# A change to a kernel

A Trainium2 kernel in raw Bass for eight cores. Each change is traced through the code before it is run; then its result is given, and at the end why.

## The inputs

From the reference program:

~~~python
D_MODEL = 1024
BATCH = 32
SEQ = 256
DEPTH = 2
DEC_BATCH = 4
DEC_SEQ = 1024
GRID_W = 64
W_MIX = D_MODEL
W_RET = 3 * D_MODEL // 8
H_RET = 6
DK_RET = W_RET // H_RET
DV_RET = W_RET // H_RET
W_SSD = 3 * D_MODEL // 8
P_SSD = 64
H_SSD = W_SSD // P_SSD
N_SSD = 128
G_SSD = 2
SSD_CONV = 4
CONV_CH = W_SSD + 2 * G_SSD * N_SSD
W_LRU = W_MIX - W_RET - W_SSD
LRU_BLOCKS = 4
LRU_BW = W_LRU // LRU_BLOCKS
LRU_CONV = 4
LRU_C = 8.0
D_FF = ((8 * D_MODEL // 3 + 127) // 128) * 128
FFN_CONV = 3
CHUNK = 64
ROPE_BASE = 10000.0
EPS = 1e-6
IN_DIM = 4 * W_RET + W_SSD + CONV_CH + H_SSD + 2 * W_LRU
F32 = jnp.float32
def setup_inputs(seed: int = 0) -> dict:
    key = jax.random.key(seed)
    ks = jax.random.split(key, 40)
    nrm = lambda k, shape, s: jax.random.normal(k, shape, F32) * s
    gain = lambda k, shape: 1.0 + nrm(k, shape, 0.02)
    g0 = 1.0 - 2.0 ** (-5.0 - jnp.arange(H_RET, dtype=F32))
    ret_base = jnp.log(g0) - jnp.log1p(-g0)
    dt0 = jnp.exp(jax.random.uniform(ks[16], (DEPTH, 2, H_SSD), F32, math.log(1e-3), math.log(1e-1)))
    u0 = jax.random.uniform(ks[26], (DEPTH, 2, W_LRU), F32, 0.9, 0.999)
    a0 = u0 ** (1.0 / LRU_C)
    return {
        "x_prompt": nrm(ks[0], (BATCH, SEQ, D_MODEL), 1.0),
        "x_sample": nrm(ks[1], (DEC_BATCH, DEC_SEQ, D_MODEL), 1.0),
        "c": nrm(ks[2], (DEC_BATCH, D_MODEL), 1.0),
        "c_ctx": nrm(ks[3], (D_MODEL,), 1.0),
        "state_ret": nrm(ks[4], (DEC_BATCH, DEPTH, 2, H_RET, DK_RET, DV_RET), 1.0),
        "state_ssd": nrm(ks[5], (DEC_BATCH, DEPTH, 2, H_SSD, N_SSD, P_SSD), 0.1),
        "state_lru": nrm(ks[6], (DEC_BATCH, DEPTH, 2, W_LRU), 0.5),
        "w_ada": nrm(ks[7], (DEPTH, D_MODEL, 6 * D_MODEL), 0.5 * D_MODEL ** -0.5),
        "b_ada": nrm(ks[8], (DEPTH, 6 * D_MODEL), 0.01),
        "norm1_g": gain(ks[9], (DEPTH, D_MODEL)),
        "norm2_g": gain(ks[10], (DEPTH, D_MODEL)),
        "w_in": nrm(ks[11], (DEPTH, D_MODEL, IN_DIM), D_MODEL ** -0.5),
        "ret_decay": ret_base + nrm(ks[12], (DEPTH, 2, H_RET), 0.1),
        "ret_norm_g": gain(ks[13], (DEPTH, W_RET)),
        "ssd_conv_w": nrm(ks[14], (DEPTH, SSD_CONV, CONV_CH), SSD_CONV ** -0.5),
        "ssd_conv_b": nrm(ks[15], (DEPTH, CONV_CH), 0.01),
        "ssd_dt_bias": dt0 + jnp.log(-jnp.expm1(-dt0)),
        "ssd_a_log": jnp.log(jax.random.uniform(ks[17], (DEPTH, 2, H_SSD), F32, 1.0, 16.0)),
        "ssd_d": gain(ks[18], (DEPTH, H_SSD)),
        "ssd_norm_g": gain(ks[19], (DEPTH, W_SSD)),
        "lru_conv_w": nrm(ks[20], (DEPTH, LRU_CONV, W_LRU), LRU_CONV ** -0.5),
        "lru_conv_b": nrm(ks[21], (DEPTH, W_LRU), 0.01),
        "lru_w_a": nrm(ks[22], (DEPTH, 2, LRU_BLOCKS, LRU_BW, LRU_BW), LRU_BW ** -0.5),
        "lru_b_a": nrm(ks[23], (DEPTH, 2, W_LRU), 0.01),
        "lru_w_x": nrm(ks[24], (DEPTH, 2, LRU_BLOCKS, LRU_BW, LRU_BW), LRU_BW ** -0.5),
        "lru_b_x": nrm(ks[25], (DEPTH, 2, W_LRU), 0.01),
        "lru_lambda": jnp.log(a0) - jnp.log1p(-a0),
        "w_out": nrm(ks[27], (DEPTH, W_MIX, D_MODEL), W_MIX ** -0.5),
        "ffn_w_up": nrm(ks[28], (DEPTH, D_MODEL, 2 * D_FF), D_MODEL ** -0.5),
        "ffn_conv_w": nrm(ks[29], (DEPTH, FFN_CONV, 2 * D_FF), FFN_CONV ** -0.5),
        "ffn_conv_b": nrm(ks[30], (DEPTH, 2 * D_FF), 0.01),
        "ffn_w_down": nrm(ks[31], (DEPTH, D_FF, D_MODEL), D_FF ** -0.5),
        "final_norm_g": gain(ks[32], (D_MODEL,)),
    }
~~~

## The kernel

This version passes the check below. Parts that the changes do not touch are left out, as marked.

~~~python
import numpy as np
from contextlib import ExitStack
import concourse.bass as bass
import concourse.mybir as mybir
from concourse.bass_utils import run_bass_kernel_spmd
F32 = mybir.dt.float32
BF16 = mybir.dt.bfloat16
AF = mybir.ActivationFunctionType
ALU = mybir.AluOpType
AX = mybir.AxisListType
D = 1024
L = 2
NSEG = 6
SEGT = 256
T = NSEG * SEGT
NT = T // 128
W_RET = 384
W_SSD = 384
N_SSD = 128
CONV_CH = 896
W_LRU = 256
D_FF = 2816
IN_DIM = 3334
EPS = 1e-6
EXTRA = 204768
GROUPS = ((0, 4), (4, 2))
PK_N1, PK_N2, PK_BADA, PK_RNG, PK_SNG = 0, 8, 16, 64, 67
PK_SCW, PK_SCB, PK_LCW, PK_LCB, PK_LBA, PK_LBX, PK_LLAM = 70, 98, 105, 113, 115, 119, 123
PK_FCW, PK_FCB, PK_RDEC, PK_DTB, PK_ALOG, PK_SSDD = 128, 260, 304, 322, 334, 346
NPK = 352
CT_P, CT_N, CT_I, CT_E, NCT = 0, 384, 768, 1280, 1284
def piece_list():
    pl = []
    for i in range(12):
        pl.append((("ada", i), "w_ada", i * 512, 512, D))
    for pi, nm in enumerate(("q", "k", "v", "g")):
        pl.append(((nm,), "w_in", pi * 384, 384, D))
    pl.append((("z",), "w_in", 1536, 384, D))
    pl.append((("dt",), "w_in", 2816, 6, D))
    pl.append((("xbc", 0), "w_in", 1920, 512, D))
    pl.append((("xbc", 1), "w_in", 2432, 384, D))
    pl.append((("lru",), "w_in", 2822, 512, D))
    for fc in range(8):
        pl.append((("out", fc), "w_out", fc * 128, 128, D))
    for pi in range(6):
        nfc = 4 if pi < 5 else 2
        pl.append((("upv", pi), "ffn_w_up", pi * 512, nfc * 128, D))
        pl.append((("upg", pi), "ffn_w_up", D_FF + pi * 512, nfc * 128, D))
    for fc in range(8):
        pl.append((("dn", fc), "ffn_w_down", fc * 128, 128, D_FF))
    return pl
def piece_offsets():
    offs, o = {}, 0
    for (name, srcn, col0, ncols, K) in piece_list():
        offs[name] = (o, K // 128, ncols)
        o += (K // 128) * ncols
    return offs, o
class Marks:
    def __init__(self, nc, stack, known):
        self.nc, self.stack, self.known = nc, stack, known
        self.sems, self.count, self.value = {}, {}, {}
    def sem(self, name):
        if name not in self.sems:
            self.sems[name] = self.stack.enter_context(self.nc.semaphore(name))
            self.count[name] = 0
        return self.sems[name]
    def tick(self, name, *key, by=1):
        sem = self.sem(name)
        self.count[name] += by
        assert (name, key) not in self.value, (name, key)
        self.value[name, key] = self.count[name]
        return sem, by
    def note(self, name, *key):
        self.sem(name)
        self.value[name, key] = self.count[name]
    def at(self, name, *key):
        return self.sem(name), (self.known[name, key] if self.known else 1)
class Lane:
    def __init__(self, e):
        self.e, self.met = e, {}
    def wait_ge(self, sem, value):
        if value > self.met.get(id(sem), 0):
            self.met[id(sem)] = value
            self.e.wait_ge(sem, value)
class Arena:
    def __init__(self, nc, base=16512, limit=229344):
        self.nc, self.base, self.top, self.limit, self.n, self.peak = nc, base, base, limit, 0, base
    def alloc(self, name, shape, dt):
        nbytes = int(np.prod(shape[1:])) * (4 if dt == F32 else 2)
        off = (self.top + 31) // 32 * 32
        assert off + nbytes <= self.limit, f"SBUF overflow allocating {name}: {off + nbytes}"
        self.top = off + nbytes
        self.peak = max(self.peak, self.top)
        self.n += 1
        return self.nc.alloc_sbuf_tensor_at(f"{name}_{self.n}", list(shape), dt, offset=off)
    def mark(self):
        return self.top
    def release(self, m):
        self.top = m
def bc(ap, shape):
    return ap.to_broadcast(list(shape))
class Obj:
    pass
def emit(known):
    nc = bass.Bass("TRN2", target_bir_lowering=False)
    din = lambda name, shape: nc.dram_tensor(name, list(shape), F32, kind="ExternalInput").ap()
    dout = lambda name, shape: nc.dram_tensor(name, list(shape), F32, kind="ExternalOutput").ap()
# ... lines 108 to 119 left out
    POFF, WTOT = piece_offsets()
# ... lines 121 to 125 left out
    with ExitStack() as st:
        M = Marks(nc, st, known)
        at, tick = M.at, M.tick
        AR = Arena(nc)
        pd = [st.enter_context(nc.psum_tensor(f"psd{i}", [128, 1024], F32)) for i in range(4)]
# ... lines 131 to 155 left out
        NSLOT = 3
        wbuf = [AR.alloc(f"wbuf{i}", [128, 4096], BF16) for i in range(NSLOT)]
        here = AR.mark()
        AR.release(EXTRA)
        wbuf += [AR.alloc(f"wbuf{NSLOT + i}", [128, 4096], BF16) for i in range(3)]
        AR.release(here)
        TRI = [cmat[:, 0, :], cmat[:, 1, :]]
        STRICT = [cmat[:, 2, :], cmat[:, 3, :]]
        ONESF = cmat[:, 4, :]
# ... lines 165 to 168 left out
        def layout(nseg):
            B = Obj()
# ... lines 171 to 180 left out
            R = Obj()
# ... lines 182 to 210 left out
            U = Obj()
# ... lines 212 to 219 left out
            U.lst = AR.alloc("lst", [128, nseg, 4], F32)
            B.lru = U
            AR.release(mixer)
            Z = Obj()
            Z.SZ = AR.alloc("SZtok", [128, nch, 384], BF16)
            Z.BCT = AR.alloc("BCT", [128, 4, ntok], BF16)
            Z.XS = AR.alloc("XStok", [128, nch, 384], BF16)
            Z.Bt = AR.alloc("Btok", [128, nch, 256], BF16)
            Z.dt = AR.alloc("dtT", [128, 2, nch, 6], F32)
            Z.la = AR.alloc("laT", [128, 2, nch, 6], F32)
            Z.sm = AR.alloc("smT", [128, 3, 2, nch, 6], F32)
            Z.dte = AR.alloc("dte", [128, 2, nch, 6], F32)
            Z.S0 = AR.alloc("S0s", [128, 2, 384], F32)
            proj = AR.mark()
            Z.ca = [AR.alloc(f"cacc{i}", [128, 2, 256], F32) for i in range(4)]
            Z.xsb = [AR.alloc(f"xsb{i}", [128, 512], BF16) for i in range(2)]
            AR.release(proj)
            Z.X = AR.alloc("X", [128, 2, 6, 128], F32)
            Z.W = [AR.alloc(f"Wd{i}", [128, 2, 384], F32) for i in range(2)]
            Z.Sm = AR.alloc("Sm", [128, 2, 2, 128], F32)
            Z.A = [AR.alloc(f"As{i}", [128, 2, 6, 128], BF16) for i in range(2)]
            Z.V = [AR.alloc(f"V{i}", [128, 2, 384], BF16) for i in range(2)]
            Z.S = [AR.alloc(f"Sst{i}", [128, 2, 384], F32) for i in range(3)]
            Z.Vs = [AR.alloc(f"Vss{i}", [128, 2, 384], BF16) for i in range(2)]
            Z.t = [AR.alloc(f"ti{i}", [128, 2, 384], F32) for i in range(1)]
            Z.un = [AR.alloc(f"unb{i}", [128, 384], BF16) for i in range(2)]
            Z.ss = AR.alloc("ss", [128, 2], F32)
            Z.jk = AR.alloc("junk", [128, 384], BF16)
            AR.release(top)
            Z.Sbf = AR.alloc("Sbfs", [128, nch, 2, 384], BF16)
            B.ssd = Z
            AR.release(top)
            B.h2T = AR.alloc("h2T", [128, 8, nseg, 258], BF16)
            B.actT = AR.alloc("actT", [128, 22, ntok], BF16)
            proj = AR.mark()
            B.n2 = (AR.alloc("sq", [128, 8, 512], BF16), AR.alloc("rstd2", [128, nseg // 2, 512], F32), AR.alloc("tmpx", [128, 4, 512], F32))
            AR.release(proj)
            B.uacc = [AR.alloc(f"uacc{i}", [128, 2, 256], F32) for i in range(8)]
            return B
        bufs = [layout(nseg) for (_, nseg) in GROUPS]
        AR.release(top)
        fin = (AR.alloc("sq", [128, 8, 512], BF16), AR.alloc("rstd", [128, 512], F32))
        yo = AR.alloc("yo", [128, 2, 512], F32)
        ADA = {(0, 0): dict(q=(4,), k=(5,), v=(6, 7), s=(8, 9, 10, 11)), (0, 1): dict(q=(0,), k=(1,), v=(2, 3), s=(4, 5)),
               (1, 0): dict(q=(6,), k=(7,), v=(8, 9), s=(10, 11)), (1, 1): dict(q=(), k=(), v=(), s=())}
        order = [(0, 0, ("ada", i)) for i in range(4)]
        for l in range(L):
            for g in range(2):
                la = 1 if (l, g) == (0, 1) else l
                for n in ("q", "k", "v", "g"):
                    order += [(l, g, (n,))] + [(la, 0, ("ada", i)) for i in ADA[l, g].get(n, ())]
                order += [(la, 0, ("ada", i)) for i in ADA[l, g]["s"]]
                order += [(l, g, (n,)) for n in ("lru", "dt", "z")]
                order += [(l, g, ("xbc", 0)), (l, g, ("xbc", 1))]
                order += [(l, g, ("out", fc)) for fc in range(8)]
                for pi in range(6):
                    order += [(l, g, ("upv", pi)), (l, g, ("upg", pi))]
                order += [(l, g, ("dn", fc)) for fc in range(8)]
        place = {k: i for i, k in enumerate(order)}
        slot_of, before = [], []
        free = {s: -1 for s in range(6)}
        for i, (l, g, name) in enumerate(order):
            wide = place[l, 0, ("out", 2)] <= i < (place[1, 0, ("q",)] if l == 0 else len(order))
            s = min((s for s in free if wide or s < NSLOT), key=lambda s: free[s])
            slot_of.append(s)
            before.append(free[s])
            free[s] = i
        USER = dict(ada="pe_ada", q="pe_rp", k="pe_rp", v="pe_rp", g="pe_rp", z="pe_sz", dt="pe_sdt", xbc="pe_sx",
                    lru="pe_lg", out="pe_out", upv="pe_up", upg="pe_up", dn="pe_dn")
        def wview(i):
            _, nk, ncols = POFF[order[i][2]]
            return bass.AP(wbuf[slot_of[i]], 0, [[4096, 128], [ncols, nk], [1, ncols]])
        def load_upto(q, e, l, g, name):
            for i in range(load_upto.n, place[l, g, name] + 1):
                pl, _, pname = order[i]
                s, j = slot_of[i], before[i]
                if j >= 0:
                    q.wait_ge(*at(USER[order[j][2][0]], "piece", j))
                if s >= NSLOT and (j < 0 or j < place[pl, 0, ("out", 0)]):
                    for other in ("pe", "act", "dve"):
                        q.wait_ge(*at(f"end_{other}", pl, 0, "ssdscan"))
                    for o in OUTS:
                        q.wait_ge(*at(o, "end", pl, 0, "ssdscan"))
                off, nk, ncols = POFF[pname]
                e.dma_start(out=wbuf[s][:, 0:nk * ncols], in_=wpk_d[pl][:, off:off + nk * ncols]).then_inc(*tick(f"w{s}", i, by=16))
            load_upto.n = max(load_upto.n, place[l, g, name] + 1)
        load_upto.n = 0
        OUTS = ["out_S0", "out_S1", "out_S2", "out_lru", "out_ret"]
        def stage_end(q, e, me, *k):
            if me != "sp":
                e.drain().then_inc(*tick(f"end_{me}", *k))
            for other in ("pe", "act", "dve", "pool"):
                if other != me:
                    q.wait_ge(*at(f"end_{other}", *k))
            for o in OUTS if k[-1] in ("retscan", "ssdscan", "lru") else ():
                if me == "sp":
                    M.note(o, "end", *k)
                q.wait_ge(*at(o, "end", *k))
        def pair(t):
            return t[:].rearrange("p (a b) -> p a b", a=2)
        def chunk(h, kc, c):
            return h[:, kc, c // 2, 1 + c % 2 * 128:129 + c % 2 * 128]
        both = [(l, g, seg0, nseg) for l in range(L) for g, (seg0, nseg) in enumerate(GROUPS)]
        def sp_ret(q, e, l, g, R, seg0, nseg):
            ntok = nseg * SEGT
            if g == 0:
                for d in range(2):
                    e.dma_start(out=R.S0[:, d, :], in_=s0ret_d[l, d]).then_inc(*tick("ld_s0", l, g, "ret", d, by=16))
                for i in range(2):
                    e.dma_start(out=R.rope[i][:], in_=rope_d[i, seg0 * SEGT:seg0 * SEGT + ntok, :].rearrange("(c p) f -> p c f", p=128)).then_inc(*tick("ld_rope", l, i, by=16))
            for n in range(nseg):
                q.wait_ge(*(at("dve_rS", l, n) if g == 0 else at("act_kv", l, g, n)))
                for d in range(2):
                    s = n if d == 0 or g == 1 else nseg - 1 - n
                    e.dma_start(out=oret_d[seg0 + s, l, d], in_=R.KVs[:, s, d, :]).then_inc(*tick("out_ret", l, g, n, d, by=16))
        def sp_program(e):
            q = Lane(e)
            for l in range(L):
                e.dma_start(out=pk[:, l, :], in_=pk_d[l]).then_inc(*tick("ld_c", "pk", l, by=16))
                e.dma_start(out=s0lru[:, l, :], in_=s0lru_d[l]).then_inc(*tick("ld_c", "s0", l, by=16))
            e.dma_start(out=pkf[:], in_=pkf_d).then_inc(*tick("ld_c", "pkf", by=16))
            e.dma_start(out=flags[:], in_=flags_d).then_inc(*tick("ld_c", "flags", by=16))
            for j in range(5):
                e.dma_start(out=cmat[:, j, :], in_=cmat_d[j]).then_inc(*tick("ld_c", "cmat", j, by=16))
            for kc in range(8):
                e.dma_start(out=cTf[:, kc, :], in_=cT_d[kc * 128:(kc + 1) * 128, :]).then_inc(*tick("ld_c", "cT", kc, by=16))
            e.dma_start(out=bufs[0].ctab[:], in_=ctab_d).then_inc(*tick("ld_tab", 0, by=16))
            for g, ts_ in ((0, slice(0, 1024)), (1, slice(1024, 1536))):
                for kc in range(8):
                    e.dma_start(out=xT[:, kc, ts_], in_=xT_d[kc * 128:(kc + 1) * 128, ts_]).then_inc(*tick(f"ld_x{g}", kc, by=16))
            stage_end(q, e, "sp", "setup")
            for l, g, seg0, nseg in both:
                B, nch = bufs[g], nseg * 2
                gt0, ntok = seg0 * SEGT, nseg * SEGT
                if g == 0 and l > 0:
                    e.dma_start(out=B.ctab[:], in_=ctab_d).then_inc(*tick("ld_tab", l, by=16))
                stage_end(q, e, "sp", l, g, "start")
                stage_end(q, e, "sp", l, g, "norm1")
                sp_ret(q, e, l, g, B.ret, seg0, nseg)
                stage_end(q, e, "sp", l, g, "retscan")
                q.wait_ge(*at("dve_lst", l, g))
                e.dma_start(out=olru_d[l, :, seg0:seg0 + nseg, :], in_=B.lru.lst[:]).then_inc(*tick("out_lru", l, g, by=16))
                stage_end(q, e, "sp", l, g, "lru")
                for d in range(2):
                    e.dma_start(out=B.ssd.S0[:, d, :], in_=s0ssd_d[l, d]).then_inc(*tick("ld_s0", l, g, "ssd", d, by=16))
                stage_end(q, e, "sp", l, g, "ssdproj")
# ... lines 366 to 378 left out
        def pe_piece(q, l, g, name):
            i = place[l, g, name]
            q.wait_ge(*at(f"w{slot_of[i]}", i))
            return wview(i), i
        def pe_norm(q, e, k, sq, ntb):
            for tb in range(ntb):
                for kc in range(8):
                    q.wait_ge(*at("act_sq", *k, tb, kc))
                    if kc == 0 and tb > 0:
                        q.wait_ge(*at("act_rstd", *k, tb - 1))
                    ins = e.matmul(out=ps[1][:, :], lhsT=onesb[:], rhs=sq[:, kc, :], start=(kc == 0), stop=(kc == 7))
                    ins.then_inc(*tick("pe_sumsq", *k, tb, kc))
        def pe_ret(q, e, l, g, R, hT, nseg):
            nch, ntb = nseg * 2, nseg // 2
            K = (l, g)
            def turn(i):
                src = R.qtmp[i % 4][:] if i < nch else R.Ktok[:, i - nch, :]
                q.wait_ge(*(at("dve_rope", *K, i) if g == 0 else at("act_rp", *K, i)))
                if i >= 2:
                    q.wait_ge(*at("act_rT", *K, i - 2))
                for fc in range(3):
                    ins = e.matmul(out=ps[5 + i % 2][:, fc * 128:(fc + 1) * 128], lhsT=src[:, fc * 128:(fc + 1) * 128], rhs=identb[:], start=True, stop=True)
                ins.then_inc(*tick("pe_rT", *K, i))
            for pi, nm in enumerate(("q", "k", "v")):
# ... lines 403 to 413 left out
                M.note("pe_rp", "piece", wi)
                for piece in ADA[l, g][nm] if nm != "v" else ():
                    pe_ada(q, e, 1 if (l, g) == (0, 1) else l, piece)
            q.wait_ge(*at("dve_vc", *K, nch - 1))
            q.wait_ge(*at("act_rT", *K, 2 * nch - 1))
            for n in range(nseg):
# ... lines 420 to 428 left out
                ins.then_inc(*tick("pe_rkv", *K, n))
            for piece in ADA[l, g]["v"]:
                pe_ada(q, e, 1 if (l, g) == (0, 1) else l, piece)
            wv, wi = pe_piece(q, l, g, ("g",))
# ... lines 433 to 442 left out
            def scores(x):
                tb, fc, s2, hp = x // 12, x // 4 % 3, x // 2 % 2, x % 2
                seg = slice((2 * tb + s2) * 256, (2 * tb + s2 + 1) * 256)
                if x >= 3:
                    q.wait_ge(*at("dve_rA", *K, x - 3))
                for jb in range(2):
                    c = 2 * (2 * tb + s2) + jb
                    ins = e.matmul(out=ps[x % 3][:, jb * 256:(jb + 1) * 256], lhsT=R.KTp[:, hp, fc, c * 128:(c + 1) * 128], rhs=R.QT[:, fc, seg], start=True, stop=True)
                ins.then_inc(*tick("pe_rsc", *K, x))
            def variance(y):
                q.wait_ge(*at("act_rsq", *K, y))
                if y > 0:
                    q.wait_ge(*at("act_rln", *K, y - 1))
                e.matmul(out=ps[5], lhsT=blk64[:], rhs=R.sq[y % 2][:], start=True, stop=True).then_inc(*tick("pe_rvar", *K, y))
            scores(0)
            for x in range(12 * ntb):
# ... lines 459 to 461 left out
                if x + 1 < 12 * ntb:
                    scores(x + 1)
                late = ADA[l, g]["s"]
                if x % 5 == 4 and x // 5 < len(late):
                    pe_ada(q, e, 1 if (l, g) == (0, 1) else l, late[x // 5])
                q.wait_ge(*at("dve_rA", *K, x))
                if x % 4 == 0 and y >= 2:
                    q.wait_ge(*at("dve_ryt", *K, y - 2))
                for jb in range(2):
                    ins = e.matmul(out=oc, lhsT=R.Vp[:, 2 * s + jb, 2 * fc + hp, :], rhs=R.A[x % 3][:, jb, :], start=(hp == 0 and jb == 0), stop=(g == 1 and hp == 1 and jb == 1))
                ins.then_inc(*tick("pe_ro", *K, x))
                if hp == 1 and g == 0:
                    q.wait_ge(*at("pool_Qs", l, s))
                    q.wait_ge(*at("dve_rSbf", l, nseg - 1))
                    for d in range(2):
                        ins = e.matmul(out=oc, lhsT=R.Sbf[:, s, d, fc, :], rhs=R.Qs[s % 2][:, d, fc, :], start=False, stop=(d == 1))
                    ins.then_inc(*tick("pe_rin", l, x))
                if x % 4 == 1 and y > 0:
                    variance(y - 1)
            variance(3 * ntb - 1)
        def pe_lru(q, e, l, g, U, hT, nseg):
            ntb = nseg // 2
            K = (l, g)
            wv, wi = pe_piece(q, l, g, ("lru",))
            q.wait_ge(*at("dve_halo1", *K))
            for i in range(2 * ntb):
# ... lines 488 to 512 left out
        def pe_ssdproj(q, e, l, g, Z, hT, nseg):
            nch, ntb = nseg * 2, nseg // 2
            K = (l, g)
# ... lines 516 to 536 left out
            def turn(i):
                fc, p = divmod(i, ntb)
                q.wait_ge(*at("act_xs", *K, i))
                if i > 0:
                    q.wait_ge(*at("act_xsT", *K, i - 1))
                for c in range(4):
                    src = Z.xsb[i % 2][:, c * 128:(c + 1) * 128] if fc < 3 else Z.BCT[:, fc - 3, (4 * p + c) * 128:(4 * p + c + 1) * 128]
                    ins = e.matmul(out=ps[7][:, c * 128:(c + 1) * 128], lhsT=src, rhs=identb[:], start=True, stop=True)
                ins.then_inc(*tick("pe_xsT", *K, i))
            for x in range(7 * ntb):
                fc, p = divmod(x, ntb)
                if fc % 4 == 0 and p == 0:
                    wv, wi = pe_piece(q, l, g, ("xbc", fc // 4))
                if x >= 3:
                    q.wait_ge(*at("dve_conv", *K, x - 3))
# ... lines 552 to 556 left out
                ins.then_inc(*tick("pe_sx", *K, x))
                if fc in (3, 6) and p == ntb - 1:
                    M.note("pe_sx", "piece", wi)
                if 2 <= x < 5 * ntb + 2:
# ... lines 561 to 563 left out
        def pe_ssdscan(q, e, l, g, Z, nch):
            K = (l, g)
# ... lines 566 to 587 left out
            def turn(c):
                q.wait_ge(*at("act_un", *K, c))
                if c > 0:
                    q.wait_ge(*at("act_syc", *K, c - 1))
                for fc in range(3):
                    ins = e.matmul(out=ps[5][:, fc * 128:(fc + 1) * 128], lhsT=Z.un[c % 2][:, fc * 128:(fc + 1) * 128], rhs=identb[:], start=True, stop=True)
                ins.then_inc(*tick("pe_syT", *K, c))
            decay(0)
            for c in range(nch):
                if c + 1 < nch:
                    decay(c + 1)
                q.wait_ge(*at("act_Sbf", *K, max(c, nch - 1 - c)))
                if c > 0:
                    q.wait_ge(*at("dve_st", *K, c - 1, 0))
# ... lines 602 to 618 left out
        def pe_ada(q, e, l, piece):
            wv, wi = pe_piece(q, l, 0, ("ada", piece))
            for j4 in range(4):
                fc = piece * 4 + j4
                for kc in range(8):
                    ins = e.matmul(out=ps[7][:, fc * 2:fc * 2 + 2], lhsT=wv[:, kc, j4 * 128:(j4 + 1) * 128], rhs=scT[:, kc, :], start=(kc == 0), stop=(kc == 7))
            ins.then_inc(*tick("pe_ada", "piece", wi))
        def pe_square(q, e, l, g, i, ntb, sq):
            q.wait_ge(*at("act_sq2", l, g, i))
            e.matmul(out=ps[6 + i % ntb], lhsT=onesb[:], rhs=sq[:, i % 8, :], start=(i // ntb == 0), stop=(i // ntb == 7)).then_inc(*tick("pe_sumsq2", l, g, i))
        def pe_program(e):
# ... lines 630 to 632 left out
            for l, g, seg0, nseg in both:
                B, nch, ntb = bufs[g], nseg * 2, nseg // 2
                hT = B.hT
                if l == 0 and g == 0:
                    q.wait_ge(*at("act_scT"))
                    for piece in range(4):
# ... lines 639 to 643 left out
                stage_end(q, e, "pe", l, g, "retscan")
                pe_lru(q, e, l, g, B.lru, hT, nseg)
                stage_end(q, e, "pe", l, g, "lru")
                pe_ssdproj(q, e, l, g, B.ssd, hT, nseg)
                stage_end(q, e, "pe", l, g, "ssdproj")
# ... lines 649 to 679 left out
                for fc in range(8):
                    wv, wi = pe_piece(q, l, g, ("dn", fc))
                    for tb in range(ntb):
                        i = fc * ntb + tb
# ... lines 684 to 695 left out
        def act_norm(q, e, k, bufs3, ntb, seg0, hT, Ax, sh0):
            sq, rstd, tmpx = bufs3 if len(bufs3) == 3 else (*bufs3, None)
            for tb in range(ntb):
                t0 = (seg0 + 2 * tb) * SEGT
# ... lines 700 to 731 left out
        def B_ycT(g):
            return bufs[g].ycT
# ... lines 734 to 748 left out
        def act_ret(q, e, l, g, R, nseg):
            nch, ntb = nseg * 2, nseg // 2
            K = (l, g)
# ... lines 752 to 764 left out
            for i in range(3 * nch):
                if i >= 2 * nch or g == 1:
                    q.wait_ge(*at("pe_rp", *K, i))
                if i >= 2 * nch:
# ... lines 769 to 798 left out
        def act_lru(q, e, l, g, U, nseg):
            ntb = nseg // 2
            K = (l, g)
# ... lines 802 to 839 left out
        def act_ssdproj(q, e, l, g, Z, nseg):
            nch, ntb = nseg * 2, nseg // 2
            K = (l, g)
# ... lines 843 to 851 left out
            def turned(i):
                fc, p = divmod(i, ntb)
                dst = Z.XS[:, 4 * p:4 * p + 4, fc * 128:(fc + 1) * 128] if fc < 3 else Z.Bt[:, 4 * p:4 * p + 4, (fc - 3) * 128:(fc - 2) * 128]
                q.wait_ge(*at("pe_xsT", *K, i))
                e.activation(out=dst, in_=ps[7].rearrange("p (a b) -> p a b", a=4), func=AF.Copy).then_inc(*tick("act_xsT", *K, i))
            def gated(x):
                fc, p = divmod(x, ntb)
                q.wait_ge(*at("dve_conv", *K, x))
                if fc < 3 and x >= 2:
                    q.wait_ge(*at("pe_xsT", *K, x - 2))
                dst = Z.xsb[x % 2][:] if fc < 3 else Z.BCT[:, fc - 3, p * 512:(p + 1) * 512]
                e.activation(out=dst.rearrange("p (a b) -> p a b", a=2), in_=Z.ca[x % 4][:], func=AF.Silu).then_inc(*tick("act_xs", *K, x))
# ... lines 864 to 877 left out
        def act_ssdscan(q, e, l, g, Z, nch, seg0):
            K = (l, g)
            for n in range(nch):
# ... lines 881 to 884 left out
                for d in range(2):
                    c = n if d == 0 else nch - 1 - n
                    seg = seg0 + c // 2
                    fl = flags[:, seg:seg + 1] if d == 0 else flags[:, seg + 1:seg + 2]
                    ins = e.activation(out=Z.Sbf[:, c, d, :], in_=Z.S[n % 3][:, d, :], func=AF.Copy if n == 0 or n % 2 else AF.Identity, scale=1.0 if n == 0 or n % 2 else fl)
                ins.then_inc(*tick("act_Sbf", *K, n))
            def weights(c):
                q.wait_ge(*at("pe_sE", *K, c))
                if c >= 2:
                    q.wait_ge(*at("dve_As", *K, c - 2))
                e.activation(out=Z.W[c % 2][:], in_=pair(pd[0])[:, :, 0:384], func=AF.Exp).then_inc(*tick("act_W", *K, c))
            def out(c):
                q.wait_ge(*at("pe_syT", *K, c))
                for fc in range(3):
                    ins = e.activation(out=B_ycT(g)[:, 3 + fc, c * 128:(c + 1) * 128], in_=ps[5][:, fc * 128:(fc + 1) * 128], func=AF.Copy, scale=pk[:, l, PK_SNG + fc:PK_SNG + fc + 1])
                ins.then_inc(*tick("act_syc", *K, c))
# ... lines 901 to 920 left out
        def act_program(e):
# ... lines 922 to 929 left out
            q.wait_ge(*at("act_set", 1))
            e.activation(out=tmp4[:], in_=tmp4[:], func=AF.Ln, bias=1.0).then_inc(*tick("act_set", "lru"))
            stage_end(q, e, "act", "setup")
            q.wait_ge(*at("dve_eps"))
            for l, g, seg0, nseg in both:
# ... lines 935 to 944 left out
                stage_end(q, e, "act", l, g, "retscan")
                act_lru(q, e, l, g, B.lru, nseg)
                stage_end(q, e, "act", l, g, "lru")
                act_ssdproj(q, e, l, g, B.ssd, nseg)
                stage_end(q, e, "act", l, g, "ssdproj")
# ... lines 950 to 968 left out
        def dve_norm(q, e, k, bufs3, ntb, seg0):
            for tb in range(ntb):
                t0 = (seg0 + 2 * tb) * SEGT
                q.wait_ge(*at("act_rstd", *k, tb))
                for kc in range(8):
                    if kc >= 4 or tb > 0:
                        q.wait_ge(*at("act_h", *k, *((tb, kc - 4) if kc >= 4 else (tb - 1, kc + 4))))
                    e.tensor_tensor(out=bufs3[2][:, kc % 4, :], in0=xT[:, kc, t0:t0 + 512], in1=bufs3[1][:] if k[2] == 1 else bufs3[1][:, tb, :], op=ALU.mult).then_inc(*tick("dve_tmpx", *k, tb, kc))
        def dve_mod(q, e, l, p0, p1):
            c = slice(p0 * 4, p1 * 4)
            q.wait_ge(*at("pe_ada", "piece", place[l, 0, ("ada", p1 - 1)]))
            e.tensor_tensor(out=modT[:, l, c, :], in0=ps[7][:, p0 * 8:p1 * 8].rearrange("p (a b) -> p a b", b=2), in1=bc(pk[:, l, PK_BADA + p0 * 4:PK_BADA + p1 * 4].unsqueeze(2), [128, (p1 - p0) * 4, 2]), op=ALU.add).then_inc(*tick("dve_ada", l, p0))
            q.wait_ge(*at("dve_ada", l, p0))
            for Ax, sc0, ng in ((A1, 8, PK_N1), (A2, 32, PK_N2)):
                if p0 * 4 < sc0 + 8 <= p1 * 4:
                    e.tensor_scalar(out=Ax[:, l], in0=modT[:, l, sc0:sc0 + 8, :], scalar1=1.0, scalar2=None, op0=ALU.add).then_inc(*tick("dve_ada", l, "s", sc0))
                    q.wait_ge(*at("dve_ada", l, "s", sc0))
                    e.tensor_tensor(out=Ax[:, l], in0=Ax[:, l], in1=bc(pk[:, l, ng:ng + 8].unsqueeze(2), [128, 8, 2]), op=ALU.mult).then_inc(*tick("dve_mod", l, sc0))
# ... lines 987 to 1006 left out
        def dve_ret(q, e, l, g, B, seg0, nseg):
            R = B.ret
            nch, ntb = nseg * 2, nseg // 2
            K = (l, g)
# ... lines 1011 to 1069 left out
            def normed(y):
                tb, fc = y // 3, y % 3
                t = slice(tb * 512, (tb + 1) * 512)
                yt = R.rstd[y % 2]
                q.wait_ge(*at("act_rrs", *K, y))
                e.scalar_tensor_tensor(out=yt[:], in0=ps[3 + y % 2], scalar=pk[:, l, PK_RNG + fc:PK_RNG + fc + 1], in1=yt[:], op0=ALU.mult, op1=ALU.mult).then_inc(*tick("dve_ryt", *K, y))
                q.wait_ge(*at("dve_ryt", *K, y))
                e.tensor_tensor(out=B.ycT[:, fc, t], in0=yt[:], in1=R.SG[:, fc, t], op=ALU.mult).then_inc(*tick("dve_ry", *K, y))
            for x in range(12 * ntb):
# ... lines 1079 to 1082 left out
                e.tensor_tensor(out=R.A[x % 3][:], in0=ps[x % 3].rearrange("p (a b) -> p a b", a=2), in1=bass.AP(rmask, h * 384 + 128, [[6 * 384, 128], [-128, 2], [1, 256]]), op=ALU.mult).then_inc(*tick("dve_rA", *K, x))
                if x % 4 == 3 and x > 3:
                    normed(x // 4 - 1)
            normed(3 * ntb - 1)
# ... lines 1087 to 1092 left out
        def dve_halo(q, e, h, l, g, seg0, nseg, right, name, done):
            lk8 = flags[:, seg0 + 1:seg0 + nseg].unsqueeze(1)
            q.wait_ge(*done)
            e.tensor_tensor(out=h[:, :, 1:nseg, 0], in0=h[:, :, 0:nseg - 1, 256], in1=bc(lk8, [128, 8, nseg - 1]), op=ALU.mult)
            for r in range(right):
                ins = e.tensor_tensor(out=h[:, :, 0:nseg - 1, 257 + r], in0=h[:, :, 1:nseg, 1 + r], in1=bc(lk8, [128, 8, nseg - 1]), op=ALU.mult)
            ins.then_inc(*tick(name, l, g))
        def dve_lru(q, e, l, g, B, seg0, nseg):
            U = B.lru
            ntb, ntok = nseg // 2, nseg * SEGT
            K = (l, g)
# ... lines 1104 to 1156 left out
        def dve_ssdproj(q, e, l, g, Z, seg0, nseg):
            nch, ntb = nseg * 2, nseg // 2
            K = (l, g)
# ... lines 1160 to 1177 left out
        def dve_ssdscan(q, e, l, g, Z, seg0, nseg):
            nch = nseg * 2
            K = (l, g)
# ... lines 1181 to 1184 left out
            for n in range(nch):
                old, new = Z.S[n % 3], Z.S[(n + 1) % 3]
                q.wait_ge(*at("dve_S", *K, n - 1, "new"))
                if n >= 2:
                    q.wait_ge(*at("act_Sbf", *K, n - 2))
                if n >= 3 and n % 2 == 0:
                    q.wait_ge(*at(f"out_S{(n + 1) % 3}", *K, n - 3, 1))
                cd = bass.AP(Z.sm, (4 * nch + n) * 6, [[36 * nch, 128], [(2 * nch - 1 - 2 * n) * 6, 2], [1, 6], [0, 64]])
# ... lines 1193 to 1226 left out
        def dve_residual(q, e, l, g, seg0, ntb, prod, done, bank, col0):
            for fc in range(8):
                for tb in range(ntb):
                    i = fc * ntb + tb
                    q.wait_ge(*at(prod, l, g, i))
                    ts_ = slice((seg0 + 2 * tb) * SEGT, (seg0 + 2 * tb + 2) * SEGT)
                    e.scalar_tensor_tensor(out=xT[:, fc, ts_], in0=bank(i)[:, :], scalar=modT[:, l, col0 + fc, g:g + 1], in1=xT[:, fc, ts_], op0=ALU.mult, op1=ALU.add).then_inc(*tick(done, l, g, i))
        def dve_program(e):
# ... lines 1235 to 1243 left out
            q.wait_ge(*at("act_set", "ssd"))
            e.tensor_scalar_mul(out=ssdA[:], in0=ssdA[:], scalar1=-1.0)
            q.wait_ge(*at("act_set", "lru"))
            e.tensor_scalar_mul(out=lruh[:, :, 8:12], in0=tmp4[:], scalar1=-4.0)
            e.tensor_scalar_mul(out=lruh[:, :, 0:8], in0=pk[:, :, PK_LBA:PK_LBA + 8], scalar1=0.5).then_inc(*tick("dve_setup"))
            stage_end(q, e, "dve", "setup")
            q.wait_ge(*at("ld_c", "cT", 7))
            for l, g, seg0, nseg in both:
                B, nch, ntb, ntok = bufs[g], nseg * 2, nseg // 2, nseg * SEGT
                if g == 0:
                    dve_tables(q, e, l)
                if l == 0 and g == 0:
                    dve_mod(q, e, 0, 0, 4)
                stage_end(q, e, "dve", l, g, "start")
                for edge, s in ((0, 0), (257, nseg - 1), (258, nseg - 1)):
                    e.memset(ap=B.hT[:, :, s, edge:edge + 1], constant=0.0)
                dve_norm(q, e, (l, g, 1), B.n1, ntb, seg0)
                dve_halo(q, e, B.hT, l, g, seg0, nseg, 2, "dve_halo1", at("act_h", l, g, 1, ntb - 1, 7))
                stage_end(q, e, "dve", l, g, "norm1")
                dve_ret(q, e, l, g, B, seg0, nseg)
                stage_end(q, e, "dve", l, g, "retscan")
                dve_lru(q, e, l, g, B, seg0, nseg)
                stage_end(q, e, "dve", l, g, "lru")
                dve_ssdproj(q, e, l, g, B.ssd, seg0, nseg)
                stage_end(q, e, "dve", l, g, "ssdproj")
                dve_ssdscan(q, e, l, g, B.ssd, seg0, nseg)
                stage_end(q, e, "dve", l, g, "ssdscan")
                dve_residual(q, e, l, g, seg0, ntb, "pe_out", "dve_res1", lambda i: ps[1 + i % 5], 16)
                for edge in (0, 257):
                    e.memset(ap=B.h2T[:, :, 0 if edge == 0 else nseg - 1, edge:edge + 1], constant=0.0)
                dve_norm(q, e, (l, g, 2), B.n2, ntb, seg0)
                dve_halo(q, e, B.h2T, l, g, seg0, nseg, 1, "dve_halo2", at("act_h", l, g, 2, ntb - 1, 7))
                def dve_gate(i):
                    q.wait_ge(*at("act_silu", l, g, i))
                    q.wait_ge(*at("dve_up", l, g, 2 * i))
                    e.tensor_tensor(out=B.actT[:, i // ntb, (i % ntb) * 512:(i % ntb + 1) * 512].rearrange("p (a b) -> p a b", a=2), in0=B.uacc[(2 * i + 1) % 8][:], in1=B.uacc[2 * i % 8][:], op=ALU.mult).then_inc(*tick("dve_actT", l, g, i))
                for fc in range(22):
                    for p in range(ntb):
                        i = fc * ntb + p
                        for vg in range(2):
                            u = 2 * i + vg
                            ua, u3 = B.uacc[u % 8], pair(pd[u % 3])
                            wc = PK_FCW + (vg * 22 + fc) * 3
                            q.wait_ge(*at("act_utap", l, g, u))
                            e.scalar_tensor_tensor(out=ua[:], in0=u3[:, :, 0:256], scalar=pk[:, l, wc:wc + 1], in1=ua[:], op0=ALU.mult, op1=ALU.add).then_inc(*tick("dve_up_t", l, g, u))
                            q.wait_ge(*at("dve_up_t", l, g, u))
                            e.scalar_tensor_tensor(out=ua[:], in0=u3[:, :, 2:258], scalar=pk[:, l, wc + 2:wc + 3], in1=ua[:], op0=ALU.mult, op1=ALU.add).then_inc(*tick("dve_up", l, g, u))
                        if i > 0:
                            dve_gate(i - 1)
                dve_gate(22 * ntb - 1)
                dve_residual(q, e, l, g, seg0, ntb, "pe_dn", "dve_res2", lambda i: ps[i % 7], 40)
                stage_end(q, e, "dve", l, g, "ffn")
            rstd = fin[1]
            for tb in range(3):
                q.wait_ge(*at("act_rstd", "f", 0, 0, tb))
                for kc in range(8):
                    if kc >= 2 or tb > 0:
                        q.wait_ge(*at(f"yout{kc % 2}", *((tb, kc - 2) if kc >= 2 else (tb - 1, kc + 6))))
                    e.scalar_tensor_tensor(out=yo[:, kc % 2, :], in0=xT[:, kc, tb * 512:(tb + 1) * 512], scalar=pkf[:, kc:kc + 1], in1=rstd[:], op0=ALU.mult, op1=ALU.mult).then_inc(*tick("dve_yo", tb, kc))
        def load_late(q, e, l, g, n):
            for i in ADA[l, g]["s"][0:n]:
                load_upto(q, e, 1 if (l, g) == (0, 1) else l, 0, ("ada", i))
        def pool_ret(q, e, l, g, R, nseg):
            nch = nseg * 2
            K = (l, g)
            e.memset(ap=R.KTp[:], constant=0.0)
            e.memset(ap=R.Vp[:], constant=0.0)
            if g == 0:
                e.memset(ap=R.Sbf[:], constant=0.0)
            e.drain().then_inc(*tick("pool_zero", *K))
            load_upto(q, e, l, g, ("v",))
            q.wait_ge(*at("act_tab", l, "end"))
            for c in range(nch):
                q.wait_ge(*at("act_rp", *K, 2 * nch + c))
                if c >= 4:
                    q.wait_ge(*at("pe_rkv", *K, c // 2 - 2))
                for d in range(2):
                    ins = e.tensor_tensor(out=R.Vs[:, c % 4, d, :].rearrange("p (a b) -> p a b", a=6), in0=R.Vtok[:, c, :].rearrange("p (a b) -> p a b", a=6), in1=bc(rend[:, d, c % 2, :].unsqueeze(2), [128, 6, 64]), op=ALU.mult)
                ins.then_inc(*tick("pool_Vs", *K, c))
            load_upto(q, e, l, g, ("g",))
            if g == 0:
                q.wait_ge(*at("act_rT", *K, 2 * nch - 1))
                q.wait_ge(*at("act_tab", l, "dec"))
                for s in range(nseg):
                    if s >= 2:
                        q.wait_ge(*at("pe_rin", l, 12 * ((s - 2) // 2) + 4 * 2 + 2 * (s % 2) + 1))
                    for d in range(2):
                        ins = e.tensor_tensor(out=R.Qs[s % 2][:, d, :, :], in0=R.QT[:, :, s * 256:(s + 1) * 256], in1=rdec[:, d, :, :], op=ALU.mult)
                    ins.then_inc(*tick("pool_Qs", l, s))
                    if s == 1:
                        load_late(q, e, l, g, 2)
            load_late(q, e, l, g, 4)
        def pool_ssdscan(q, e, l, g, Z, nch):
            K = (l, g)
            six = lambda a: a.rearrange("p (a b) -> p a b", a=6)
            q.wait_ge(*at("dve_dte", *K))
            for n in range(nch):
                if n >= 2:
                    q.wait_ge(*at("pe_skv", *K, n - 2))
                for d in range(2):
                    c = n if d == 0 else nch - 1 - n
                    ins = e.tensor_tensor(out=six(Z.Vs[n % 2][:, d, :]), in0=six(Z.XS[:, c, :]), in1=bc(Z.dte[:, d, c, :].unsqueeze(2), [128, 6, 64]), op=ALU.mult)
                ins.then_inc(*tick("pool_Vss", *K, n))
            for c in range(nch):
                if c > 0:
                    q.wait_ge(*at("pe_sE", *K, c - 1))
                for d in range(2):
                    ins = e.tensor_tensor(out=Z.X[:, d, :, :], in0=bc(TRI[d].unsqueeze(1), [128, 6, 128]), in1=bc(Z.la[:, d, c, :].unsqueeze(2), [128, 6, 128]), op=ALU.mult)
                ins.then_inc(*tick("pool_X", *K, c))
                if c >= 2:
                    q.wait_ge(*at("pe_so", *K, c - 2))
                for d in range(2):
                    ins = e.tensor_tensor(out=six(Z.V[c % 2][:, d, :]), in0=six(Z.XS[:, c, :]), in1=bc(Z.dt[:, d, c, :].unsqueeze(2), [128, 6, 64]), op=ALU.mult)
                ins.then_inc(*tick("pool_V", *K, c))
        def pool_program(e):
            q = Lane(e)
            for l in range(L):
                for j in range(8):
                    e.dma_start(out=lruw[:, l * 8 + j, :], in_=lruw_d[l, j]).then_inc(*tick("ld_pool", "lruw", l, j, by=16))
            e.dma_start(out=identb[:], in_=cmat_d[5]).then_inc(*tick("ld_pool", "identb", by=16))
            e.dma_start(out=onesb[:], in_=cmat_d[4]).then_inc(*tick("ld_pool", "onesb", by=16))
            load_upto(q, e, 0, 0, ("ada", 2))
            stage_end(q, e, "pool", "setup")
            q.wait_ge(*at("ld_c", "cT", 7))
            for l, g, seg0, nseg in both:
                B, nch = bufs[g], nseg * 2
                load_upto(q, e, l, g, ("k",))
                stage_end(q, e, "pool", l, g, "start")
                stage_end(q, e, "pool", l, g, "norm1")
                pool_ret(q, e, l, g, B.ret, nseg)
                stage_end(q, e, "pool", l, g, "retscan")
                load_upto(q, e, l, g, ("z",))
                stage_end(q, e, "pool", l, g, "lru")
                load_upto(q, e, l, g, ("out", 1))
                stage_end(q, e, "pool", l, g, "ssdproj")
                pool_ssdscan(q, e, l, g, B.ssd, nch)
                stage_end(q, e, "pool", l, g, "ssdscan")
                load_upto(q, e, l, g, ("out", 7))
                load_upto(q, e, l, g, ("dn", 7))
                stage_end(q, e, "pool", l, g, "ffn")
        with nc.Block() as block:
            block.tensor(pe_program)
            block.scalar(act_program)
            block.vector(dve_program)
            block.gpsimd(pool_program)
            block.sync(sp_program)
    return nc, M
def build_program():
    _, counted = emit({})
    return emit(counted.value)[0]
def core_segments(core):
    if core < 4:
        return [("s", core, i) for i in range(4)] + [("p", 2 * core, 0), ("p", 2 * core + 1, 0)]
    b0 = 8 + 6 * (core - 4)
    return [("p", b0 + i, 0) for i in range(6)]
def _rep(v):
    return np.broadcast_to(np.asarray(v, np.float32).reshape(1, -1), (128, np.asarray(v).size))
def _fm(v, nchunk):
    return np.asarray(v, np.float32).reshape(nchunk, 128).T
def make_consts():
    j = np.arange(128)
    tri_f = (j[:, None] <= j[None, :]).astype(np.float32)
    tri_b = (j[:, None] >= j[None, :]).astype(np.float32)
    strict_f = (j[:, None] > j[None, :]).astype(np.float32)
    strict_b = (j[:, None] < j[None, :]).astype(np.float32)
    ones = np.ones((128, 128), np.float32)
    ident = np.eye(128, dtype=np.float32)
    return np.stack([tri_f, tri_b, strict_f, strict_b, ones, ident])
def make_positions():
    p, y = np.arange(128)[:, None], np.arange(384)[None, :]
    i = np.arange(256)
    ct = np.zeros((128, NCT), np.float32)
    ct[:, CT_P:CT_P + 384] = np.maximum(y - 128 - p, 0)
    ct[:, CT_N:CT_N + 384] = np.maximum(p + 128 - y, 0)
    ct[:, CT_I:CT_I + 256], ct[:, CT_I + 256:CT_I + 512] = i + 1, 256 - i
    for jb in range(2):
        ct[:, CT_E + jb] = 255 - (jb * 128 + p[:, 0])
        ct[:, CT_E + 2 + jb] = jb * 128 + p[:, 0]
    return ct
def make_rope_tables():
    half = 16
    freqs = (np.float32(10000.0) ** (-np.arange(half, dtype=np.float32) / np.float32(half))).astype(np.float32)
    rows = np.repeat(np.arange(16), 64).astype(np.float32)
    cols = np.tile(np.arange(64), 16).astype(np.float32)
    cos = np.zeros((1024, 2, 2, 16), np.float32)
    sin = np.zeros((1024, 2, 2, 16), np.float32)
    for rc, pos in enumerate((rows, cols)):
        ang = (pos[:, None] * freqs[None, :]).astype(np.float32)
        c, s = np.cos(ang).astype(np.float32), np.sin(ang).astype(np.float32)
        cos[:, rc, 0], cos[:, rc, 1] = c, c
        sin[:, rc, 0], sin[:, rc, 1] = -s, s
    return cos.reshape(1024, 64), sin.reshape(1024, 64)
def prep_inputs(inp):
    f32 = lambda a: np.ascontiguousarray(np.asarray(a, np.float32))
    shared = {"cmat": make_consts(), "ctab": make_positions()}
    offs, wtot = piece_offsets()
    wpk = np.empty((L, 128, wtot), np.float32)
    for l in range(L):
# ... lines 1442 to 1491 left out
    for core in range(8):
# ... lines 1493 to 1525 left out
        m.update({"xT": np.ascontiguousarray(x.T), "cT": cT, "flags": flags, "s0_ret": s0_ret,
                  "s0_ssd": s0_ssd, "s0_lru": s0_lru, "rope": rope})
        per_core.append(m)
    return per_core
_PROG = {}
def kernel(**inputs):
# ... lines 1532 to 1535 left out
    B, SQ = 32, 256
# ... lines 1537 to 1556 left out
~~~

## The check

Each version is built for the chip and then run in the instruction-level simulator with its race detector on. The run must end, and the outputs must be finite and agree with the reference within bounds. A version can fail by a data race, a semaphore race, a deadlock, NaN or inf, wrong values, a read of memory that it has not written, or a refusal by the build. The simulator fills memory that was never written with NaN and refuses most reads of bytes that still belong to an earlier tile.

## Change 1, to the kernel above

~~~diff
--- before.py
+++ after.py
@@ -289,8 +289,9 @@
         def wview(i):
             _, nk, ncols = POFF[order[i][2]]
             return bass.AP(wbuf[slot_of[i]], 0, [[4096, 128], [ncols, nk], [1, ncols]])
-        def load_upto(q, e, l, g, name):
-            for i in range(load_upto.n, place[l, g, name] + 1):
+        def load_free(q, e, upto):
+            while load_free.n < len(order) and before[load_free.n] <= upto:
+                i = load_free.n
                 pl, _, pname = order[i]
                 s, j = slot_of[i], before[i]
                 if j >= 0:
@@ -302,8 +303,8 @@
                         q.wait_ge(*at(o, "end", pl, 0, "ssdscan"))
                 off, nk, ncols = POFF[pname]
                 e.dma_start(out=wbuf[s][:, 0:nk * ncols], in_=wpk_d[pl][:, off:off + nk * ncols]).then_inc(*tick(f"w{s}", i, by=16))
-            load_upto.n = max(load_upto.n, place[l, g, name] + 1)
-        load_upto.n = 0
+                load_free.n += 1
+        load_free.n = 0
         OUTS = ["out_S0", "out_S1", "out_S2", "out_lru", "out_ret"]
         def stage_end(q, e, me, *k):
             if me != "sp":
@@ -1300,9 +1301,6 @@
                     if kc >= 2 or tb > 0:
                         q.wait_ge(*at(f"yout{kc % 2}", *((tb, kc - 2) if kc >= 2 else (tb - 1, kc + 6))))
                     e.scalar_tensor_tensor(out=yo[:, kc % 2, :], in0=xT[:, kc, tb * 512:(tb + 1) * 512], scalar=pkf[:, kc:kc + 1], in1=rstd[:], op0=ALU.mult, op1=ALU.mult).then_inc(*tick("dve_yo", tb, kc))
-        def load_late(q, e, l, g, n):
-            for i in ADA[l, g]["s"][0:n]:
-                load_upto(q, e, 1 if (l, g) == (0, 1) else l, 0, ("ada", i))
         def pool_ret(q, e, l, g, R, nseg):
             nch = nseg * 2
             K = (l, g)
@@ -1311,7 +1309,7 @@
             if g == 0:
                 e.memset(ap=R.Sbf[:], constant=0.0)
             e.drain().then_inc(*tick("pool_zero", *K))
-            load_upto(q, e, l, g, ("v",))
+            load_free(q, e, place[l, g, ("v",)] - 1)
             q.wait_ge(*at("act_tab", l, "end"))
             for c in range(nch):
                 q.wait_ge(*at("act_rp", *K, 2 * nch + c))
@@ -1320,7 +1318,7 @@
                 for d in range(2):
                     ins = e.tensor_tensor(out=R.Vs[:, c % 4, d, :].rearrange("p (a b) -> p a b", a=6), in0=R.Vtok[:, c, :].rearrange("p (a b) -> p a b", a=6), in1=bc(rend[:, d, c % 2, :].unsqueeze(2), [128, 6, 64]), op=ALU.mult)
                 ins.then_inc(*tick("pool_Vs", *K, c))
-            load_upto(q, e, l, g, ("g",))
+            load_free(q, e, place[l, g, ("v",)])
             if g == 0:
                 q.wait_ge(*at("act_rT", *K, 2 * nch - 1))
                 q.wait_ge(*at("act_tab", l, "dec"))
@@ -1331,8 +1329,8 @@
                         ins = e.tensor_tensor(out=R.Qs[s % 2][:, d, :, :], in0=R.QT[:, :, s * 256:(s + 1) * 256], in1=rdec[:, d, :, :], op=ALU.mult)
                     ins.then_inc(*tick("pool_Qs", l, s))
                     if s == 1:
-                        load_late(q, e, l, g, 2)
-            load_late(q, e, l, g, 4)
+                        load_free(q, e, place[l, g, ("g",)])
+            load_free(q, e, place[l, g, ("lru",)] - 1)
         def pool_ssdscan(q, e, l, g, Z, nch):
             K = (l, g)
             six = lambda a: a.rearrange("p (a b) -> p a b", a=6)
@@ -1362,24 +1360,23 @@
                     e.dma_start(out=lruw[:, l * 8 + j, :], in_=lruw_d[l, j]).then_inc(*tick("ld_pool", "lruw", l, j, by=16))
             e.dma_start(out=identb[:], in_=cmat_d[5]).then_inc(*tick("ld_pool", "identb", by=16))
             e.dma_start(out=onesb[:], in_=cmat_d[4]).then_inc(*tick("ld_pool", "onesb", by=16))
-            load_upto(q, e, 0, 0, ("ada", 2))
+            load_free(q, e, -1)
             stage_end(q, e, "pool", "setup")
             q.wait_ge(*at("ld_c", "cT", 7))
             for l, g, seg0, nseg in both:
                 B, nch = bufs[g], nseg * 2
-                load_upto(q, e, l, g, ("k",))
+                load_free(q, e, place[l, g, ("q",)] - 1)
                 stage_end(q, e, "pool", l, g, "start")
                 stage_end(q, e, "pool", l, g, "norm1")
                 pool_ret(q, e, l, g, B.ret, nseg)
                 stage_end(q, e, "pool", l, g, "retscan")
-                load_upto(q, e, l, g, ("z",))
+                load_free(q, e, place[l, g, ("lru",)])
                 stage_end(q, e, "pool", l, g, "lru")
-                load_upto(q, e, l, g, ("out", 1))
+                load_free(q, e, place[l, g, ("xbc", 0)])
                 stage_end(q, e, "pool", l, g, "ssdproj")
                 pool_ssdscan(q, e, l, g, B.ssd, nch)
                 stage_end(q, e, "pool", l, g, "ssdscan")
-                load_upto(q, e, l, g, ("out", 7))
-                load_upto(q, e, l, g, ("dn", 7))
+                load_free(q, e, place[l, g, ("dn", 7)])
                 stage_end(q, e, "pool", l, g, "ffn")
         with nc.Block() as block:
             block.tensor(pe_program)
~~~

### Trace

1. The diff, hunk by hunk.
 - Hunk 1: `load_upto` becomes `load_free(q, e, upto)`. The stop test changes from a piece's place to `before[load_free.n] <= upto`. It touches `wbuf` slots 0 to 5, semaphores `w0` to `w5`, and the waits on `USER` and `end_*`.
 - Hunk 2: the counter becomes `load_free.n`, stepped once per DMA.
 - Hunk 3: `load_late` is removed.
 - Hunks 4 to 6 (`pool_ret`): bounds `place[v] - 1`, `place[v]`, `place[g]` at `s == 1`, and `place[lru] - 1` at the end.
 - Hunk 7 (`pool_program`): bounds -1, `place[q] - 1`, `place[lru]`, `place[xbc 0]` and `place[dn 7]`.
 - No buffer, PSUM bank or shape changes.

2. Indices for (l, g) = (0, 0), from the loop that builds `order`: ada0-3 = 0-3, q = 4, ada4 = 5, k = 6, ada5 = 7, v = 8, ada6 = 9, ada7 = 10, g = 11, ada8-11 = 12-15, lru = 16, dt = 17, z = 18, xbc0 = 19, xbc1 = 20, out0 = 21, out1 = 22, out2 = 23. While `wide` is false only slots 0, 1 and 2 are eligible, and `min` takes the one with the oldest occupant. So `before` is -1 for pieces 0, 1, 2 and i - 3 for pieces 3 to 22.

3. Where `wide` begins: `wide = place[l, 0, ("out", 2)] <= i < ...` turns true at i = 23. There `free` is {0: 21, 1: 22, 2: 20, 3: -1, 4: -1, 5: -1}. The minimum is -1, first met at s = 3, so `slot_of[23] = 3` and `before[23] = -1`. Pieces 24 and 25 take slots 4 and 5, also with -1. Hence `before` is not monotonic: ..., 18, 19, -1, -1, -1, 20. The new stop test assumes that a small `before` means a piece may be loaded now; whether that holds at 23 is tested in step 7.

4. Setup and start. `load_free(-1)` issues pieces 0, 1, 2 and stops at 3 (`before` 0), as ("ada", 2) did. `load_free(place q - 1 = 3)` issues 3 to 6, waiting on pieces 0 to 3 through `pe_ada`. The old `load_upto(k)` also reached 6, so the waits are the same. PE runs `for piece in range(4)` behind `act_scT`; some of those lines are left out. Piece 3 needs only the first new load, which waits on piece 0, so no loop is visible.

5. `pool_ret`, first call. The bound is 7, so pieces 7 to 10 are issued with waits on 4, 5, 6 and 7. Question: does waiting for piece 7 (ada5) here block PE before ada5? PE runs q, ada4, k, ada5. Their weights are pieces 4, 5, 6, 7; piece 7 is issued after piece 4 is done, and 8 after 5. `pool_zero` is ticked before this call, and `pool_Vs` is needed only later, by the k-v products. The rope side of DVE and ACT is partly left out, but no printed line makes it wait on a Pool event after `pool_zero`. Nothing printed closes a cycle.

6. The rest of `pool_ret`.
 - Bound 8 issues piece 11 behind v; that is the old g load.
 - At `s == 1`, bound 11 issues 12, 13 and 14. Piece 14 waits on g (11), whose weights are already issued. The g projection stands in PE's program before the attention loop that needs `pool_Qs`. Pool can wait there.
 - After the s loop, bound 15 issues 15 to 18, behind pieces 12 to 15. `late[x // 5]` consumes those at x = 4, 9, 14 and 19 of 24 trips (ntb = 2). `pool_Qs` for every s has been issued by then, so PE can reach x = 19.
 - After retscan, bound 16 issues 19, which waits on `pe_lg` for lru. PE's `pe_lru` precedes its lru stage end, and Pool's retscan end is already ticked. This closes.

7. After the lru stage comes `load_free(q, e, place[l, g, ("xbc", 0)])`, bound 19, with `load_free.n` = 20.
 - n = 20: `before` 17 <= 19, waits for dt, issues xbc1.
 - n = 21: 18 <= 19, waits for z, issues out0.
 - n = 22: 19 <= 19, waits for `pe_sx` of xbc0, issues out1.
 - n = 23: -1 <= 19 is true, so the loop goes on to out2, where the old call stopped at ("out", 1).

 For i = 23, j = -1 skips the `USER` wait. But `s >= NSLOT and (j < 0 or ...)` holds with s = 3, so Pool executes `q.wait_ge(*at("end_pe", 0, 0, "ssdscan"))`.

8. Can that wait be met? Pool is still ahead of `stage_end(q, e, "pool", l, g, "ssdproj")`, so `end_pool` for ssdproj has not been ticked. In PE, `end_pe` for ssdscan is ticked by a `stage_end` that follows `stage_end(q, e, "pe", l, g, "ssdproj")`. That earlier call drains, increments `end_pe` for ssdproj, then loops over `("pe", "act", "dve", "pool")` and waits on `end_pool` for ssdproj. PE stops there. Pool waits for PE's ssdscan end; PE waits for Pool's ssdproj end. ACT and DVE make the same wait in their own ssdproj `stage_end`, and so does SP.

9. Possible escapes.
 - Could `end_pe` already hold the wanted value? `tick` counts up by one per stage, and ssdscan comes after ssdproj on PE, so the wanted value is at least one above what PE has reached. `Lane.met` only skips values already waited for on that semaphore.
 - Could Pool run past the wait? Engine queues are in order: the Trainium skill's PSUM page calls GpSimd's queue strict FIFO, and the Pool drain that ticks `end_pool` stands later in Pool's own program.
 - Could `emit` refuse? `at` looks up `("end_pe", (0, 0, "ssdscan"))`, which the counting pass recorded. All keys used exist, and `place` contains every new bound: for g = 1, `place[l, 1, ("q",)]` and the others are present. The raw builder shows no printed cycle check.

10. Remaining places, briefly. With g = 1 in layer 0, slots 3 to 5 are in rotation, and `before` becomes roughly i - 6. In layer 1 the same dip recurs where slots 3 to 5 return, but execution does not get there. Slot reuse still carries the `USER` wait on j, so no overwrite race appears up to the stall. All earlier loads needed by PE were issued.

11. Forecast. The fault is certain on every schedule: in layer 0, group 0, after the lru stage, Pool blocks on `end_pe` of ssdscan before it has signalled its end of ssdproj, which PE needs to enter ssdscan. Nothing before it is seen to race or read unwritten bytes. The run is expected to stop in a deadlock.

Verdict before the run: it deadlocks (chance of passing: 2 in 100).

### Result

The version deadlocked.

~~~text
DeadlockException: Deadlock detected!
simulate(): machine quiescent with 5 timeline(s) still parked — deadlock:
  Core 0: PL waits for PE, PE waits for PL.
  Core 0: PL is stuck at I-19313 (EventSemaphore, just after kernel.py:305): end_pe (Sem100) is 6 and must be >= 7. PE I-2216 (Drain, just after kernel.py:594) would add 1, but comes 357 instructions after I-1859, where PE is stuck; 22 more instructions would add to it.
  Core 0: PE is stuck at I-1859 (EventSemaphore, just before kernel.py:574): end_pool (Sem103) is 5 and must be >= 6. PL I-19322 (Drain, just before kernel.py:1343) would add 1, but comes 9 instructions after I-19313, where PL is stuck; 23 more instructions would add to it.
  Core 0: SP is stuck at I-20041 (EventSemaphore, just before kernel.py:371): end_pool (Sem103) is 5 and must be >= 6. PL I-19322 (Drain, just before kernel.py:1343) would add 1, but comes 9 instructions after I-19313, where PL is stuck; 23 more instructions would add to it.
  Core 0: DVE is stuck at I-15674 (EventSemaphore, just before kernel.py:1184): end_pool (Sem103) is 5 and must be >= 6. PL I-19322 (Drain, just before kernel.py:1343) would add 1, but comes 9 instructions after I-19313, where PL is stuck; 23 more instructions would add to it.
  Core 0: ACT is stuck at I-12438 (EventSemaphore, just before kernel.py:890): end_pool (Sem103) is 5 and must be >= 6. PL I-19322 (Drain, just before kernel.py:1343) would add 1, but comes 9 instructions after I-19313, where PL is stuck; 23 more instructions would add to it.
~~~

## Trying a fix

Steps 7 and 8 found it: piece 23 has `before` -1, so Pool waits for `end_pe` 7 (ssdscan) while at 6; PE, SP, DVE and ACT need `end_pool` 6 (ssdproj), at 5. The repair must stop `load_free` before extra-slot pieces, layer 1's pieces 109 to 111 included.

~~~diff
--- before.py
+++ after.py
@@ -295,4 +295,6 @@
                 pl, _, pname = order[i]
                 s, j = slot_of[i], before[i]
+                if s >= NSLOT and max(j, upto) < place[pl, 0, ("out", 0)]:
+                    break
                 if j >= 0:
                     q.wait_ge(*at(USER[order[j][2][0]], "piece", j))
~~~

The bound after lru is 19 in layer 0 and 105 in layer 1, below `out` 0 at 21 and 107, so pieces 23 and 109 now wait until the call behind ssdscan. The new risk is a piece held back too long by the other dips in (0, 1), where `before` runs 47, 50, 51, 48, 52, 54; a recount finds v issued before its use and no wait on a later Pool signal. Left-out lines remain the main doubt. Chance of passing: 90 in 100.

The patched version passed the check.

The run confirms that stopping `load_free` ahead of the first extra-slot pieces of each layer removes the cycle, and the check met no second fault behind it; the patched version was not run on a chip. The `break` cures the fault. It gives up no wanted load: pieces 26 and 112, right behind the held ones, have `before` 20 and 106, above the bounds 19 and 105. No other place needs mending.

## Why change 1 failed

The deciding rule comes from the code: an engine may not wait for a stage's end before it has signalled the end of an earlier stage that the other engines wait for. Before the change, `load_upto` stopped by place, at ("out", 1), so the ssdscan waits came after Pool's own ssdproj end. A chip would hang too (not run): the waits form a cycle, and the skill's PSUM page calls GpSimd's queue strict FIFO.

The trace in hindsight. Steps 7 and 8 decided it, and they hold.

One side remark is false. Step 10: "`before` becomes roughly i - 6". In layer 0, group 1, ada pieces carry layer 1, so `wide` is false for them: piece 54 (ada2) gets 50 and piece 55 gets 51, both i - 4, and piece 56 (g) falls back to 48. A dip therefore already occurs there. The patched version passed with that dip in place, so it does no harm.

The first result settles the doubt in step 9: the build raised no refusal. Steps 4 and 5 left a cycle open because PE, ACT and DVE lines are left out; all engines got past those stages.

To carry over. When a load loop's stop test moves from a piece's place to its slot's previous occupant, check the first use of fresh slots: a -1 passes every bound from -1 up and can carry a stage-end wait ahead of the waiting engine's own signal. Check later returns to those slots too, where an old occupant's small index does the same.
